# Interleaving the conv half of the mixer's output projection with the GLA head-norm sums and spreads on the tensor engine, plus a rename of the keep-warm counts

A Trainium2 kernel in raw Bass, reviewed for correctness before it was run.

## The reference

~~~python
import jax
import jax.numpy as jnp
from jax import lax
import numpy as np
D_MODEL = 1024
BATCH = 1
SEQ = 512
DEPTH = 2
CHUNK = 64
D_FF = 2816
D_CONV = 512
CONV_WIDTH = 31
GLA_HEADS = 4
GLA_DK = 64
GLA_DV = 128
D_GLA = GLA_HEADS * GLA_DV
D_MIX = D_CONV + D_GLA
GATE_RANK = 16
GATE_TAU = 16.0
N_MOD = 9
EPS = 1e-6
SPLITS = (D_CONV, 2 * D_CONV, 2 * D_CONV + GLA_HEADS * GLA_DK, 2 * D_CONV + 2 * GLA_HEADS * GLA_DK, 2 * D_CONV + 2 * GLA_HEADS * GLA_DK + D_GLA, 2 * D_CONV + 2 * GLA_HEADS * GLA_DK + 2 * D_GLA)
D_IN = SPLITS[-1] + GATE_RANK
kernel_name = 'hybrid_conformer_gla_macaron'
def rmsnorm(x, g):
    xf = x.astype(jnp.float32)
    y = xf * lax.rsqrt(jnp.mean(xf * xf, axis=-1, keepdims=True) + EPS)
    return (y * g.astype(jnp.float32)).astype(x.dtype)
def layernorm(x, g, b):
    xf = x.astype(jnp.float32)
    xc = xf - jnp.mean(xf, axis=-1, keepdims=True)
    y = xc * lax.rsqrt(jnp.mean(xc * xc, axis=-1, keepdims=True) + EPS)
    return (y * g.astype(jnp.float32) + b.astype(jnp.float32)).astype(x.dtype)
def modulate(h, shift, scale):
    return h * (1 + scale) + shift
def swiglu(h, w_in, w_out):
    gate, up = jnp.split(h @ w_in, 2, axis=-1)
    return (jax.nn.silu(gate) * up) @ w_out
def conformer_conv(a, b, w_dw, b_dw, g_ln, b_ln):
    u = a * jax.nn.sigmoid(b)
    u = jnp.pad(u, ((0, 0), (CONV_WIDTH - 1, 0), (0, 0)))
    y = lax.conv_general_dilated(u, w_dw.astype(u.dtype)[:, None, :], window_strides=(1,), padding='VALID', dimension_numbers=('NWC', 'WIO', 'NWC'), feature_group_count=D_CONV)
    return jax.nn.silu(layernorm(y + b_dw, g_ln, b_ln))
def gla(q, k, v, r, glr, w_gate_up, b_gate, g_norm):
    bsz, seq, _ = q.shape
    n = seq // CHUNK
    f32 = jnp.float32
    def heads(t, d):
        return t.astype(f32).reshape(bsz, n, CHUNK, GLA_HEADS, d).transpose(0, 3, 1, 2, 4)
    log_a = jax.nn.log_sigmoid((glr @ w_gate_up + b_gate).astype(f32)) / GATE_TAU
    qh = heads(q, GLA_DK) * (GLA_DK ** -0.5)
    kh = heads(k, GLA_DK)
    vh = heads(v, GLA_DV)
    bc = jnp.cumsum(heads(log_a, GLA_DK), axis=3)
    b_end = bc[:, :, :, -1:, :]
    q_fwd = qh * jnp.exp(bc)
    att_fwd = jnp.einsum('bhnik,bhnjk->bhnij', q_fwd, kh * jnp.exp(-bc))
    att_bwd = jnp.einsum('bhnik,bhnjk->bhnij', qh * jnp.exp(-bc), kh * jnp.exp(bc))
    tri = jnp.tril(jnp.ones((CHUNK, CHUNK), dtype=bool))
    o = jnp.einsum('bhnij,bhnjv->bhniv', jnp.where(tri, att_fwd, att_bwd), vh)
    u = jnp.einsum('bhnjk,bhnjv->bhnkv', kh * jnp.exp(b_end - bc), vh)
    g = jnp.exp(b_end[:, :, :, 0, :])
    def step(state, inp):
        g_c, u_c = inp
        return g_c[..., None] * state + u_c, state
    s0 = jnp.zeros((bsz, GLA_HEADS, GLA_DK, GLA_DV), f32)
    _, s_prev = lax.scan(step, s0, (jnp.moveaxis(g, 2, 0), jnp.moveaxis(u, 2, 0)))
    o = o + jnp.einsum('bhnik,nbhkv->bhniv', q_fwd, s_prev)
    o = o * lax.rsqrt(jnp.mean(o * o, axis=-1, keepdims=True) + EPS) * g_norm.astype(f32)[:, None, None, :]
    o = o.transpose(0, 2, 3, 1, 4).reshape(bsz, seq, D_GLA)
    return (o * jax.nn.silu(r.astype(f32))).astype(q.dtype)
def setup_inputs(seed: int = 0) -> dict:
    key = jax.random.key(seed)
    ks = jax.random.split(key, 26)
    L = DEPTH
    def nrm(k, shape, scale):
        return jax.random.normal(k, shape, jnp.float32) * scale
    return {
        'x': nrm(ks[0], (BATCH, SEQ, D_MODEL), 1.0),
        'c': nrm(ks[1], (BATCH, D_MODEL), 1.0),
        'w_ada': nrm(ks[2], (L, D_MODEL, N_MOD * D_MODEL), 0.5 * D_MODEL ** -0.5),
        'b_ada': nrm(ks[3], (L, N_MOD * D_MODEL), 0.02),
        'g_norm_ffn1': 1.0 + nrm(ks[4], (L, D_MODEL), 0.02),
        'w_ffn1_in': nrm(ks[5], (L, D_MODEL, 2 * D_FF), D_MODEL ** -0.5),
        'w_ffn1_out': nrm(ks[6], (L, D_FF, D_MODEL), D_FF ** -0.5),
        'g_norm_mix': 1.0 + nrm(ks[7], (L, D_MODEL), 0.02),
        'w_in': nrm(ks[8], (L, D_MODEL, D_IN), D_MODEL ** -0.5),
        'w_dw': nrm(ks[9], (L, CONV_WIDTH, D_CONV), CONV_WIDTH ** -0.5),
        'b_dw': nrm(ks[10], (L, D_CONV), 0.02),
        'g_conv_ln': 1.0 + nrm(ks[11], (L, D_CONV), 0.02),
        'b_conv_ln': nrm(ks[12], (L, D_CONV), 0.02),
        'w_gate_up': nrm(ks[13], (L, GATE_RANK, GLA_HEADS * GLA_DK), GATE_RANK ** -0.5),
        'b_gate': nrm(ks[14], (L, GLA_HEADS * GLA_DK), 0.02),
        'g_gla_norm': 1.0 + nrm(ks[15], (L, GLA_HEADS, GLA_DV), 0.02),
        'w_out': nrm(ks[16], (L, D_MIX, D_MODEL), D_MIX ** -0.5),
        'g_norm_ffn2': 1.0 + nrm(ks[17], (L, D_MODEL), 0.02),
        'w_ffn2_in': nrm(ks[18], (L, D_MODEL, 2 * D_FF), D_MODEL ** -0.5),
        'w_ffn2_out': nrm(ks[19], (L, D_FF, D_MODEL), D_FF ** -0.5),
        'g_norm_final': 1.0 + nrm(ks[20], (D_MODEL,), 0.02),
        'w_ada_final': nrm(ks[21], (D_MODEL, 2 * D_MODEL), 0.5 * D_MODEL ** -0.5),
        'b_ada_final': nrm(ks[22], (2 * D_MODEL,), 0.02),
    }
def reference(x, c, w_ada, b_ada, g_norm_ffn1, w_ffn1_in, w_ffn1_out, g_norm_mix, w_in, w_dw, b_dw, g_conv_ln, b_conv_ln, w_gate_up, b_gate, g_gla_norm, w_out, g_norm_ffn2, w_ffn2_in, w_ffn2_out, g_norm_final, w_ada_final, b_ada_final):
    bsz = x.shape[0]
    c_act = jax.nn.silu(c)
    for l in range(DEPTH):
        mod = (c_act @ w_ada[l] + b_ada[l]).reshape(bsz, N_MOD, 1, D_MODEL)
        h = modulate(rmsnorm(x, g_norm_ffn1[l]), mod[:, 0], mod[:, 1])
        x = x + 0.5 * mod[:, 2] * swiglu(h, w_ffn1_in[l], w_ffn1_out[l])
        h = modulate(rmsnorm(x, g_norm_mix[l]), mod[:, 3], mod[:, 4])
        a, b, q, k, v, r, glr = jnp.split(h @ w_in[l], SPLITS, axis=-1)
        y_conv = conformer_conv(a, b, w_dw[l], b_dw[l], g_conv_ln[l], b_conv_ln[l])
        y_gla = gla(q, k, v, r, glr, w_gate_up[l], b_gate[l], g_gla_norm[l])
        x = x + mod[:, 5] * (jnp.concatenate([y_conv, y_gla], axis=-1) @ w_out[l])
        h = modulate(rmsnorm(x, g_norm_ffn2[l]), mod[:, 6], mod[:, 7])
        x = x + 0.5 * mod[:, 8] * swiglu(h, w_ffn2_in[l], w_ffn2_out[l])
    fmod = (c_act @ w_ada_final + b_ada_final).reshape(bsz, 2, 1, D_MODEL)
    return modulate(rmsnorm(x, g_norm_final), fmod[:, 0], fmod[:, 1])
_drawn_inputs = setup_inputs
def setup_inputs(seed=0):
    import zlib
    import numpy as np
    out = dict(_drawn_inputs(seed))
    spreads = {}
    factors = {'g_norm_ffn1': 8.0,
     'g_norm_mix': 6.582,
     'b_dw': 53.677,
     'g_conv_ln': 64.0,
     'b_conv_ln': 64.0,
     'b_gate': 8.0,
     'g_gla_norm': 8.0,
     'g_norm_ffn2': 8.0,
     'g_norm_final': 9.134,
     'b_ada_final': 2.767}
    for name, (base, spread) in spreads.items():
        noise = np.random.default_rng([zlib.crc32(name.encode()), seed]).standard_normal(out[name].shape)
        drawn = base * np.exp(spread * noise) if base else spread * noise
        out[name] = jnp.asarray(drawn.astype(out[name].dtype))
    for name, factor in factors.items():
        out[name] = (out[name] * factor).astype(out[name].dtype)
    return out
~~~

## The kernel before

This version passed the check below.

Parts that the change does not touch are left out, as marked.

~~~python
from contextlib import ExitStack
import concourse.bass as bass
from concourse import mybir
F32 = mybir.dt.float32
F32R = mybir.dt.float32r
U32 = mybir.dt.uint32
ALU = mybir.AluOpType
ACT = mybir.ActivationFunctionType
P = 128
LAYERS = 2
D = 1024
T = 512
DK = D // P
D_FF = 2816
FK = D_FF // P
N_MOD = 9
SQ = 32
EPS = 1e-6
HEADS = 4
CHUNK = 64
NCHUNK = T // CHUNK
TB = T // P
TAPS = 31
HEAD_TAPS = 10
CK = 4
RANK = 16
TAU = 16.0
D_IN = 2576
KU, CU = 4, 256
AHEAD = 4
BLOCKS = D_FF // CU
PAIRS = D // CU
OUT_UNITS = -(-FK // KU)
IN_UNITS = 4 * BLOCKS
FFN_UNITS = IN_UNITS + PAIRS * OUT_UNITS
ZIN_UNITS = 20
MIX_UNITS = ZIN_UNITS + 2 * PAIRS
LAYER_UNITS = 2 * FFN_UNITS + MIX_UNITS
FFN_BASE = (0, FFN_UNITS + MIX_UNITS)
MIX_BASE = FFN_UNITS
ZIN_COLS = (0, 512, 256, 768, 1024, 1280, 1536, 1792, 2048, 2304)
GLR_COL = 2560
assert IN_UNITS % AHEAD == 0 and (PAIRS * OUT_UNITS) % AHEAD == 0 and MIX_UNITS % AHEAD == 0
assert BLOCKS % 2 == 1 and OUT_UNITS * 2 % AHEAD == 0
MIX_OUT = ((0, 0), (1, 0), (0, 1), (1, 1), (2, 0), (2, 1), (3, 0), (3, 1))
ADA_PRE = 2
ADA_SLOTS = 2
ADA_IN = (BLOCKS - 1) // 2
ADA_OUT = PAIRS // 2
assert ADA_IN + 2 * ADA_OUT == N_MOD
def trunk(nc, xT, cT, w_ada, b_adaT, g_normT, w_ffn1_in, w_ffn1_out, w_in, w_glr, w_ffn2_in, w_ffn2_out, w_out,
# ... lines 52 to 57 left out
    with ExitStack() as ctx:
        def sem(name):
            return ctx.enter_context(nc.semaphore(name))
# ... lines 61 to 72 left out
        raw = place("raw", [P, AHEAD, KU, CU])
        w_hi = place("w_hi", [P, AHEAD, KU, CU], F32R)
        w_lo = place("w_lo", [P, AHEAD, KU, CU], F32R)
        ada_raw = place("ada_raw", [P, ADA_SLOTS, D])
        ada_acc = place("ada_acc", [P, D])
        tmp = place("tmp", [P, 3, T])
        ssq = place("ssq", [P, T])
        inv = place("inv", [P, TB])
        ones = place("ones", [P, P])
        eps = place("eps", [P, 1])
        ident = place("ident", [P, P])
        fold = place("fold", [P, SQ])
        ada_part = place("ada_part", [P, D // SQ])
        mask_f = place("mask_f", [P, P])
        mask_b = place("mask_b", [P, P])
        mod = place("mod", [P, N_MOD, DK])
        b_ada = place("b_ada", [P, LAYERS * N_MOD + 2, DK])
        g_norm = place("g_norm", [P, 3 * LAYERS + 1, DK])
        gain = place("gain", [P, DK])
        gate = place("gate", [P, DK])
        c_act = place("c_act", [P, DK])
        shared = top[0]
        ffn_map = [shared]
        g_hi = place("g_hi", [P, FK, T], F32R, ffn_map)
        g_lo = place("g_lo", [P, FK, T], F32R, ffn_map)
        pre_map = [shared]
        pre = place("pre", [P, ADA_PRE, DK, D], F32, pre_map)
        pre_acc = place("pre_acc", [P, D], F32, pre_map)
        mix_map = [shared]
        PAD = TAPS - 1
        glu = place("glu", [P, CK, PAD + T], F32, mix_map)
        conv = place("conv", [P, CK, T], F32, mix_map)
        bc = place("bc", [P, 2, T], F32, mix_map)
        k_bwd = place("k_bwd", [P, 2, T], F32, mix_map)
        k_fwd = place("k_fwd", [P, 2, T], F32, mix_map)
        k_end = place("k_end", [P, 2, T], F32, mix_map)
        q_fwd = place("q_fwd", [P, 2, T], F32, mix_map)
        q_bwd = place("q_bwd", [P, 2, T], F32, mix_map)
        v = place("v", [P, TB, HEADS * P], F32, mix_map)
        att = place("att", [P, HEADS, T], F32, mix_map)
        k_endT = place("k_endT", [P, 2, T], F32, mix_map)
        prod = place("prod", [P, 3, T], F32, [mix_map[0]])
        state = place("state", [P, 2, NCHUNK - 1, P], F32, mix_map)
        r_act = place("r_act", [P, HEADS, T], F32, mix_map)
        inv_o = place("inv_o", [P, HEADS, TB], F32, mix_map)
        end_exp = place("end_exp", [P, 2, NCHUNK], F32, mix_map)
        w_dw = place("w_dw", [P, CK, TAPS], F32, mix_map)
        cols = place("cols", [P, 18], F32, mix_map)
        glr_raw = place("glr_raw", [P, DK, RANK], F32, mix_map)
        glr_w = place("glr_w", [P, DK, 2 * RANK], F32R, mix_map)
        glr = place("glr", [2 * RANK, T], F32, mix_map)
        up_w = place("up_w", [2 * RANK, 2 * P], F32, mix_map)
        restart = place("restart", [P, T], F32, mix_map)
        assert max(ffn_map[0], pre_map[0], mix_map[0]) <= nc.sbuf_usable_end, (ffn_map, pre_map, mix_map)
        b_dw, g_ln, b_ln, b_gate, g_gla = (cols[:, a:b] for a, b in ((0, 4), (4, 8), (8, 12), (12, 14), (14, 18)))
        bank = [ctx.enter_context(nc.psum_tensor(f"bank{i}", [P, T], F32)) for i in range(8)]
        IN_GATE, IN_UP, OUT_A, OUT_B = (0, 1), (2, 3), (4, 5), (6, 7)
        ADA_BANK_IN, ADA_BANK_OUT, STAT, SPREAD, SPARE = 6, 2, 1, 7, 0
        ADA_BANK_PRE = (6, 2)
        PRE_WARM = 8
        WARM_MIX = 2
        WARM = (10, 3, 5)
        w_loaded = [sem(f"w_loaded{s}") for s in range(AHEAD)]
        w_round = sem("w_round")
        w_split = sem("w_split")
        w_used = sem("w_used")
        even_done = sem("even_done")
        par_loaded = sem("par_loaded")
        pre_loaded = [sem(f"pre_loaded{b}") for b in range(ADA_PRE * DK)]
        x_loaded = sem("x_loaded")
        mixp_loaded = sem("mixp_loaded")
        ada_loaded = [sem(f"ada_loaded{s}") for s in range(ADA_SLOTS)]
        ada_mac = sem("ada_mac")
        ada_fold = sem("ada_fold")
        FOLDS = 4
        fold_ready = sem("fold_ready")
        ada_sum = sem("ada_sum")
        mod_ready = sem("mod_ready")
        pre_mac = sem("pre_mac")
        c_ready = sem("c_ready")
        const_ready = sem("const_ready")
        x_ready = sem("x_ready")
        sq_ready = sem("sq_ready")
        ssq_ready = sem("ssq_ready")
        stat_ready = sem("stat_ready")
        rms_root = sem("rms_root")
        rms_step = sem("rms_step")
        spread = sem("spread")
        gain_ready = sem("gain_ready")
        xn_ready = sem("xn_ready")
        h_round = sem("h_round")
        h_ready = sem("h_ready")
        silu_done = sem("silu_done")
        g_ready = sem("g_ready")
        g_round = sem("g_round")
        g_split = sem("g_split")
        gate_ready = sem("gate_ready")
        final_ready = sem("final_ready")
        stored = sem("stored")
        built = sem("built")
        sig_done = sem("sig_done")
        glu_done = sem("glu_done")
        tap_done = {i: sem(f"tap_done{i}") for i in (0, 2, 3)}
        tap_total = {0: TAPS, 2: TAPS, 3: HEAD_TAPS}
        pair_sum = sem("pair_sum")
        sq_sum = sem("sq_sum")
        prod_ready = sem("prod_ready")
        PROD = (TAPS, TAPS - HEAD_TAPS)
        pool_tap = sem("pool_tap")
        glrw_round = sem("glrw_round")
        glrw_split = sem("glrw_split")
        glr_done = sem("glr_done")
        glr_out = sem("glr_out")
        z_done = sem("z_done")
        soft = sem("soft")
        logsig = sem("logsig")
        scanned = sem("scanned")
        diff = sem("diff")
        exps = sem("exps")
        qk_done = sem("qk_done")
        v_out = sem("v_out")
# ... lines 194 to 200 left out
        o_mm = sem("o_mm")
        o_sq = sem("o_sq")
        o_gated = sem("o_gated")
        oss_mm = sem("oss_mm")
        o_root = sem("o_root")
        o_inv = sem("o_inv")
# ... lines 207 to 219 left out
        POOL_TAPS = sum(PROD) - 1
        BUILDS = 4
        CONSTS = 11
        def o_square(h):
            return (q_bwd if h < 2 else k_fwd)[:, h % 2, :]
        def o_tile(h):
# ... lines 226 to 228 left out
        def _(sp):
# ... lines 230 to 236 left out
            def load(unit, slot, src, tiles=KU):
                sp.wait_ge(w_split, unit + 1)
                sp.dma_start(raw[:, slot, 0:tiles, :], src).then_inc(w_loaded[slot], 16)
            def load_block(l, f, base, b, s):
# ... lines 241 to 272 left out
        def _(pool):
# ... lines 274 to 295 left out
            with pool.Fori(0, LAYERS) as l:
                with pool.Fori(0, ADA_IN) as j:
                    load_ada(l * N_MOD + j + ADA_PRE)
                with pool.Fori(0, ADA_OUT) as j:
                    load_ada(l * N_MOD + j + (ADA_PRE + ADA_IN))
                pool.wait_ge(w_used, l * LAYER_UNITS + MIX_BASE)
                pool.dma_start(w_dw[:], w_dwT[:, bass.ds(l, 1), :, :].rearrange("p l c t -> p (l c) t")).then_inc(mixp_loaded, 16)
                pool.dma_start(cols[:], mix_colsT[:, bass.ds(l, 1), :].rearrange("p l c -> p (l c)")).then_inc(mixp_loaded, 16)
# ... lines 304 to 323 left out
        def _(pe):
# ... lines 325 to 328 left out
            def unit(u, slot, banks, rhs_hi, rhs_lo, k0, total):
                pe.wait_ge(w_split, u + 1 + AHEAD)
                for k in range(KU):
                    for m in range(2):
                        mm = three(bank[banks[m]][:], w_hi[:, slot, k, m * P:(m + 1) * P], w_lo[:, slot, k, m * P:(m + 1) * P],
                                   rhs_hi[:, k0 + k, :], rhs_lo[:, k0 + k, :], k0 + k == 0, k0 + k == total - 1)
                mm.then_inc(w_used, 1)
            def unit_as_ready(u, slot, banks, rhs_hi, rhs_lo, k0, total, rounded, split, at, tiles=KU,
                              ends_pair=False):
                pe.wait_ge(w_split, u + 1 + AHEAD)
                for k in range(tiles):
                    first, last = k0 + k == 0, k0 + k == total - 1
                    w = [(w_hi[:, slot, k, m * P:(m + 1) * P], w_lo[:, slot, k, m * P:(m + 1) * P]) for m in range(2)]
                    pe.wait_ge(rounded, at + k + 1)
                    for m in range(2):
                        nc.tensor.matmul(bank[banks[m]][:], w[m][0], rhs_hi[:, k0 + k, :], start=first, stop=False)
                        nc.tensor.matmul(bank[banks[m]][:], w[m][1], rhs_hi[:, k0 + k, :], start=False, stop=False)
                    pe.wait_ge(split, at + k + 1)
                    for m in range(2):
                        mm = nc.tensor.matmul(bank[banks[m]][:], w[m][0], rhs_lo[:, k0 + k, :], start=False, stop=last)
                        if ends_pair and k == tiles - 1 and m == 0:
                            mm.then_inc(even_done, 1)
                mm.then_inc(w_used, 1)
            def unit_by_tile(u, slot, banks, rhs_hi, rhs_lo, k0, tiles=KU):
                pe.wait_ge(w_split, u + 1 + AHEAD)
                for m in range(2):
                    for k in range(tiles):
                        mm = three(bank[banks[m]][:], w_hi[:, slot, k, m * P:(m + 1) * P], w_lo[:, slot, k, m * P:(m + 1) * P],
                                   rhs_hi[:, k0 + k, :], rhs_lo[:, k0 + k, :], False, k == tiles - 1)
                    if m == 0:
                        mm.then_inc(even_done, 1)
                mm.then_inc(w_used, 1)
            def ada_flush(blk, into):
                pe.wait_ge(ada_fold, (blk - ADA_PRE + 1) * FOLDS)
                pe.wait_ge(mod_ready, blk)
                for r in range(P // SQ):
                    mm = nc.tensor.matmul(bank[into][r * SQ:(r + 1) * SQ, 0:DK], fold[:], ada_part[:, r::P // SQ],
                                          start=True, stop=True)
                mm.then_inc(ada_sum, 1)
            def column_sums(into, col, src, first, last):
                for b in range(TB):
                    mm = nc.tensor.matmul(bank[into][:, col + b:col + b + 1], src[:, b * P:(b + 1) * P], ones[:, 0:1],
                                          start=first and b == 0, stop=last, skip_group_check=True)
                return mm
            def along_tokens(into, column):
                for b in range(TB):
                    mm = nc.tensor.matmul(bank[into][:, b * P:(b + 1) * P], column[:, b:b + 1].to_broadcast([P, P]),
                                          ident[:], start=True, stop=True)
                return mm
            def keep_warm(count, into=SPARE):
                for _ in range(count):
                    nc.tensor.matmul(bank[into][:], ones[:].bitcast(F32R), ones[:, 0:1].bitcast(F32R).to_broadcast([P, T]),
                                     start=True, stop=True)
            def mean_squares(n):
                pe.wait_ge(ssq_ready, (n + 1) * DK)
                column_sums(STAT, 0, ssq, True, False)
                pe.wait_ge(sq_ready, (n + 1) * DK)
                column_sums(STAT, 0, tmp[:, 1, :], False, True).then_inc(stat_ready, 1)
            def spread_rms(n):
                pe.wait_ge(rms_step, n + 1)
                along_tokens(SPREAD, inv).then_inc(spread, 1)
            def stat(n):
                pe.wait_ge(x_ready, n * DK + DK - 2)
                keep_warm(WARM[0])
                mean_squares(n)
                keep_warm(WARM[1])
                spread_rms(n)
                keep_warm(WARM[2])
            def ffn(l, f):
                n = l * 3 + 2 * f
                base = l * LAYER_UNITS + FFN_BASE[f]
                done = (l * 2 + f) * FK
                def in_block(b, first, blk=None):
                    if not first:
                        pe.wait_ge(silu_done, done + 2 * b)
                    for c in range(2):
                        if first:
                            unit_as_ready(base + c, c, IN_GATE, h_hi, h_lo, c * KU, DK, h_round, h_ready, n * DK + c * KU)
                        else:
                            unit(base + 4 * b + c, c, IN_GATE, h_hi, h_lo, c * KU, DK)
                    if not first:
                        pe.wait_ge(g_ready, done + 2 * b)
                    for c in range(2):
                        if c == 1 and blk is not None:
                            ada_flush(blk, ADA_BANK_IN)
                        unit(base + 4 * b + 2 + c, 2 + c, IN_UP, h_hi, h_lo, c * KU, DK)
                in_block(0, True)
                with pe.Fori(0, (BLOCKS - 1) // 2) as j:
                    for i in range(2):
                        in_block(2 * j + 1 + i, False, l * N_MOD + j + ADA_PRE if f == 0 and i == 1 else None)
                with pe.Fori(0, PAIRS // 2) as j:
                    for i in range(2):
                        banks = (OUT_A, OUT_B)[i]
                        pe.wait_ge(x_ready, l * 3 * DK + 2 * f * DK + 4 * j + 2 * i + DK - 2)
                        if i == 1:
                            pe.wait_ge(mod_ready, l * N_MOD + ADA_PRE + ADA_IN + f * ADA_OUT)
                        for m in range(OUT_UNITS):
                            q = i * OUT_UNITS + m
                            u, slot = base + IN_UNITS + j * 2 * OUT_UNITS + q, q % AHEAD
                            if i == 0:
                                pe.wait_ge(g_split, done + min(m * KU + KU, FK))
                            if m == OUT_UNITS - 1:
                                if i == 1:
                                    ada_flush(l * N_MOD + j + ADA_PRE + ADA_IN + f * ADA_OUT, ADA_BANK_OUT)
                                unit_by_tile(u, slot, banks, g_hi, g_lo, m * KU, FK - m * KU)
                            else:
                                unit(u, slot, banks, g_hi, g_lo, m * KU, FK)
                stat(n + 1)
            def mixer(l):
                n = l * 3 + 1
                base = l * LAYER_UNITS + MIX_BASE
                for c in range(2):
                    unit_as_ready(base + c, c, (0, 1), h_hi, h_lo, c * KU, DK, h_round, h_ready, n * DK + c * KU)
                for i in range(1, 4):
                    for c in range(2):
                        unit(base + 2 * i + c, (2 * i + c) % AHEAD, (2 * i, 2 * i + 1), h_hi, h_lo, c * KU, DK)
                pe.wait_ge(glrw_split, l + 1)
                pe.wait_ge(glu_done, l * CK + 2)
                for k in range(DK):
                    nc.tensor.matmul(bank[0][0:2 * RANK, :], glr_w[:, k, :], h_hi[:, k, :], start=k == 0, stop=False)
                    mm = nc.tensor.matmul(bank[0][0:2 * RANK, :], glr_w[:, k, :], h_lo[:, k, :], start=False, stop=k == DK - 1)
                mm.then_inc(glr_done, 1)
                for c in range(2):
                    unit(base + 8 + c, c, (2, 3), h_hi, h_lo, c * KU, DK)
                pe.wait_ge(glr_out, l + 1)
                for t in range(2):
                    mm = nc.tensor.matmul(bank[t][:], up_w[:, t * P:(t + 1) * P], glr[:], start=True, stop=True)
# ... lines 456 to 461 left out
                for half in range(2):
                    for c in range(2):
                        pe.wait_ge(w_split, base + 12 + 2 * half + c + 1 + AHEAD)
                        slot = 2 * half + c
                        for tb in range(TB):
                            for k in range(KU):
                                kk = c * KU + k
                                mm = three(bank[vbank[tb]][:, half * CU:(half + 1) * CU],
                                           h_hi[:, kk, tb * P:(tb + 1) * P], h_lo[:, kk, tb * P:(tb + 1) * P],
                                           w_hi[:, slot, k, :], w_lo[:, slot, k, :], kk == 0, kk == DK - 1)
                        mm.then_inc(w_used, 1)
                pe.wait_ge(qk_done, l * 10 + 10)
                for t in range(2):
                    for b in range(TB):
                        mm = nc.tensor.transpose(bank[4 + t][:, b * P:(b + 1) * P], k_end[:, t, b * P:(b + 1) * P], ident[:])
                    mm.then_inc(kT_mm, 1)
                for c in range(2):
                    unit(base + 16 + c, c, (2, 3), h_hi, h_lo, c * KU, DK)
                def scores(h):
# ... lines 481 to 483 left out
                    for kk, qq, into in ((k_fwd, q_fwd, fwd), (k_bwd, q_bwd, bwd)):
                        for b in range(TB):
                            mm = nc.tensor.matmul(bank[into][:, b * P:(b + 1) * P], kk[rows, t, b * P:(b + 1) * P],
                                                  qq[rows, t, b * P:(b + 1) * P], start=True, stop=True)
                    mm.then_inc(att_mm, 1)
                pe.wait_ge(v_out, l * TB + TB)
                scores(0)
                scores(1)
                pe.wait_ge(kT_out, l * 2 + 2)
                unit(base + 18, 2, (4, 5), h_hi, h_lo, 0, DK)
                pe.wait_ge(att_sel, l * 8 + 4)
                scores(2)
                scores(3)
                unit(base + 19, 3, (4, 5), h_hi, h_lo, KU, DK)
                pe.wait_ge(r_out, l * HEADS + 2)
                pe.wait_ge(pair_sum, l + 1)
                nc.tensor.matmul(bank[2][:], ones[:], tmp[:, 0, :], start=True, stop=False)
                pe.wait_ge(tap_done[2], (l + 1) * TAPS)
                nc.tensor.matmul(bank[2][:], ones[:], conv[:, 2, :], start=False, stop=False)
                pe.wait_ge(pool_tap, (l + 1) * POOL_TAPS)
                nc.tensor.matmul(bank[2][:], ones[:], conv[:, 3, :], start=False, stop=True).then_inc(mean_mm, 1)
                def within(h):
                    for b in range(TB):
                        nc.tensor.matmul(bank[h][:, b * P:(b + 1) * P], v[:, b, h * P:(h + 1) * P],
                                         att[:, h, b * P:(b + 1) * P], start=b == 0, stop=False, skip_group_check=True)
                def from_states(h):
                    t, s = h // 2, h % 2
                    rows = slice(CHUNK * s, CHUNK * s + CHUNK)
                    pe.wait_ge(st, (l * 2 + t + 1) * (NCHUNK - 1))
                    for c in range(1, NCHUNK):
                        mm = nc.tensor.matmul(bank[h][:, c * CHUNK:(c + 1) * CHUNK], state[rows, t, c - 1, :],
                                              q_fwd[rows, t, c * CHUNK:(c + 1) * CHUNK], start=False, stop=c == NCHUNK - 1,
                                              skip_group_check=True)
                    mm.then_inc(o_mm, 1)
                pe.wait_ge(att_sel, l * 8 + 8)
                pe.wait_ge(r_out, l * HEADS + HEADS)
                within(0)
                within(1)
                for t in range(2):
                    for odd in range(2):
                        for s in range(2):
                            for b in range(TB - odd):
                                rows = slice(CHUNK * odd, CHUNK * odd + CHUNK)
                                mm = nc.tensor.matmul(
                                    bank[6 - 2 * t + odd][CHUNK * s:CHUNK * s + CHUNK, b * P:(b + 1) * P],
                                    k_endT[rows, t, b * P + CHUNK * s:b * P + CHUNK * s + CHUNK],
                                    v[rows, b, (2 * t + s) * P:(2 * t + s + 1) * P], start=True, stop=True)
                    mm.then_inc(u_mm, 1)
                pe.wait_ge(sq_sum, l * 2 + 2)
                column_sums(3, 0, glu[:, 0, PAD:PAD + T], True, False)
                pe.wait_ge(c_sq, l * CK + CK)
                column_sums(3, 0, glu[:, 3, PAD:PAD + T], False, True).then_inc(var_mm, 1)
                from_states(0)
                keep_warm(WARM_MIX, 7)
                pe.wait_ge(ln_inv, l + 1)
                along_tokens(3, inv).then_inc(ln_spread, 1)
                keep_warm(WARM_MIX, 7)
                from_states(1)
                keep_warm(WARM_MIX, 7)
                within(2)
                from_states(2)
                keep_warm(WARM_MIX, 7)
                pe.wait_ge(ln_done, l * CK + CK)
                within(3)
                from_states(3)
                out = base + ZIN_UNITS
                pe.wait_ge(y_ready, l * DK + CK)
                unit(out, 0, (4, 5), h_hi, h_lo, 0, DK)
                pe.wait_ge(o_gated, l * HEADS + 1)
                for h in range(HEADS):
                    pe.wait_ge(o_sq, l * HEADS + h + 1)
                    mm = column_sums(0, h * TB, o_square(h), h == 0, h == HEADS - 1)
                mm.then_inc(oss_mm, 1)
                pe.wait_ge(w_split, out + 1 + 1 + AHEAD)
                def conv_half(k):
                    for m in range(2):
                        mm = three(bank[6 + m][:], w_hi[:, 1, k, m * P:(m + 1) * P], w_lo[:, 1, k, m * P:(m + 1) * P],
                                   h_hi[:, k, :], h_lo[:, k, :], k == 0, False)
                    return mm
                conv_half(0)
                conv_half(1)
                pe.wait_ge(o_inv, l + 1)
                pe.wait_ge(o_gated, l * HEADS + HEADS)
                for h in range(HEADS):
                    along_tokens(h, inv_o[:, h, :]).then_inc(o_spread, 1)
                conv_half(2)
                conv_half(3).then_inc(w_used, 1)
                unit_as_ready(out + 2, 2, (4, 5), h_hi, h_lo, KU, DK, y_round, y_ready, l * DK + CK,
                              ends_pair=True)
                unit_by_tile(out + 3, 3, (6, 7), h_hi, h_lo, KU)
                unit(out + 4, 0, (0, 1), h_hi, h_lo, 0, DK)
                unit_by_tile(out + 5, 1, (0, 1), h_hi, h_lo, KU)
                unit(out + 6, 2, (2, 3), h_hi, h_lo, 0, DK)
                unit_by_tile(out + 7, 3, (2, 3), h_hi, h_lo, KU)
                stat(n + 1)
            pe.wait_ge(const_ready, CONSTS)
            pe.wait_ge(fold_ready, 1)
            for b, acc in enumerate((pre_acc, ada_acc)):
                if b:
                    mean_squares(0)
                    spread_rms(0)
                pe.wait_ge(pre_mac, (b + 1) * DK)
                for n in range(DK):
                    mm = nc.tensor.matmul(bank[ADA_BANK_PRE[b]][:, n:n + 1], acc[:, n * P:(n + 1) * P], ones[:, 0:1],
                                          start=True, stop=True)
                mm.then_inc(ada_sum, 1)
            keep_warm(PRE_WARM)
            with pe.Fori(0, LAYERS) as l:
                ffn(l, 0)
                mixer(l)
                ffn(l, 1)
        @block.scalar
        def _(act):
            def split(grp, q, tiles=KU, used=True):
                grp, slot = grp + q // AHEAD, q % AHEAD
                act.wait_ge(w_loaded[slot], grp * 16 + 16)
                if used:
                    act.wait_ge(w_used, grp * AHEAD + slot - AHEAD + 1)
                nc.scalar.activation(w_hi[:, slot, 0:tiles, :], raw[:, slot, 0:tiles, :], ACT.Copy).then_inc(w_round, 1)
            def root(n):
                act.wait_ge(stat_ready, n + 1)
                nc.scalar.activation(inv[:], bank[STAT][:, 0:TB], ACT.Sqrt, bias=eps[:, 0:1], scale=1.0 / D).then_inc(rms_root, 1)
            def norm(n, shift):
                for k in range(DK):
                    act.wait_ge(xn_ready, n * DK + k + 1)
                    nc.scalar.activation(h_hi[:, k, :], tmp[:, k % 3, :], ACT.Identity,
                                         bias=mod[:, shift, k:k + 1]).then_inc(h_round, 1)
            def square(m, slot, updates, sums):
                act.wait_ge(x_ready, updates + m + 1)
                act.wait_ge(ssq_ready, sums + m)
                nc.scalar.activation(tmp[:, slot, :], x[:, bass.ds(m, 1), :].rearrange("p k t -> p (k t)"),
                                     ACT.Square).then_inc(sq_ready, 1)
            def ffn(l, f):
                n = l * 3 + 2 * f
                grp = l * (LAYER_UNITS // AHEAD) + FFN_BASE[f] // AHEAD
                done = (l * 2 + f) * FK
                norm(n, 6 * f)
                def in_block(b, first):
                    split(grp + b, AHEAD)
                    split(grp + b, AHEAD + 1)
                    if first:
                        act.wait_ge(h_ready, n * DK + DK)
                    else:
                        act.wait_ge(g_split, done + 2 * b)
                    for i in range(2):
                        nc.scalar.activation(tmp[:, i, :], bank[IN_GATE[i]][:], ACT.Silu).then_inc(silu_done, 1)
                    split(grp + b, AHEAD + 2)
                    split(grp + b, AHEAD + 3)
                    for i in range(2):
                        act.wait_ge(g_ready, done + 2 * b + i + 1)
                        nc.scalar.activation(g_hi[:, bass.ds(2 * b + i, 1), :].rearrange("p k t -> p (k t)"), tmp[:, i, :],
                                             ACT.Copy).then_inc(g_round, 1)
                in_block(0, True)
                with act.Fori(0, (BLOCKS - 1) // 2) as j:
                    for i in range(2):
                        in_block(2 * j + 1 + i, False)
                act.wait_ge(g_split, done + FK)
                with act.Fori(0, PAIRS // 2) as j:
                    for i in range(2):
                        def step(m):
                            q = i * OUT_UNITS + m + AHEAD
                            tiles = FK % KU if q % OUT_UNITS == OUT_UNITS - 1 else KU
                            split(grp + BLOCKS + j * (2 * OUT_UNITS // AHEAD), q, tiles)
                        for m in range(OUT_UNITS - 1):
                            step(m)
                        for t in range(2):
# ... lines 650 to 653 left out
            def mixer(l):
# ... lines 655 to 743 left out
                def square_head(h):
                    act.wait_ge(o_mm, l * HEADS + h + 1)
                    nc.scalar.activation(o_square(h), bank[h][:], ACT.Square).then_inc(o_sq, 1)
                act.wait_ge(var_mm, l + 1)
                nc.scalar.activation(inv[:], bank[3][:, 0:TB], ACT.Sqrt, bias=eps[:, 0:1],
                                     scale=1.0 / (CK * P)).then_inc(ln_root, 1)
                square_head(0)
# ... lines 751 to 754 left out
                for i in range(CK):
                    act.wait_ge(c_act_done, l * CK + i + 1)
                    nc.scalar.activation(h_hi[:, i, :], conv[:, i, :], ACT.Copy).then_inc(y_round, 1)
                for h in range(1, HEADS):
                    square_head(h)
                act.wait_ge(oss_mm, l + 1)
                nc.scalar.activation(inv_o[:].rearrange("p h b -> p (h b)"), bank[0][:, 0:HEADS * TB], ACT.Sqrt,
                                     bias=eps[:, 0:1], scale=1.0 / P).then_inc(o_root, 1)
                step(20)
                for h in range(HEADS):
                    act.wait_ge(o_norm, l * HEADS + h + 1)
                    nc.scalar.activation(h_hi[:, CK + h, :], o_tile(h), ACT.Copy).then_inc(y_round, 1)
                step(21)
# ... lines 768 to 778 left out
            act.wait_ge(x_loaded, 16)
            act.wait_ge(w_split, AHEAD)
            for k in range(DK):
                if k >= 1:
# ... lines 783 to 796 left out
        def _(dve):
            def split(grp, q, tiles=KU):
                grp, slot = grp + q // AHEAD, q % AHEAD
                dve.wait_ge(w_round, grp * AHEAD + slot + 1)
                nc.vector.tensor_tensor(w_lo[:, slot, 0:tiles, :], raw[:, slot, 0:tiles, :],
                                        w_hi[:, slot, 0:tiles, :].bitcast(F32), ALU.subtract).then_inc(w_split, 1)
            def add_slice(blk, k):
                dve.wait_ge(ada_loaded[k % ADA_SLOTS], ((blk - ADA_PRE) * (DK // ADA_SLOTS) + k // ADA_SLOTS) * 16 + 16)
# ... lines 805 to 859 left out
            def ffn(l, f):
# ... lines 861 to 898 left out
                with dve.Fori(0, PAIRS // 2) as j:
                    blk = l * N_MOD + j + ADA_PRE + ADA_IN + f * ADA_OUT
                    for i in range(2):
# ... lines 902 to 909 left out
                        for t in range(2):
# ... lines 911 to 913 left out
                            else:
                                dve.wait_ge(w_used, l * LAYER_UNITS + FFN_BASE[f] + IN_UNITS + (2 * j + i + 1) * OUT_UNITS)
                            update(m, (OUT_A, OUT_B)[i][t], gate[:, bass.ds(m, 1)])
                            add_squares(t, (n + 1) * DK + m)
# ... lines 918 to 921 left out
            def mixer(l):
# ... lines 923 to 994 left out
                def select(mask, heads, banks):
                    for h, b in zip(heads, banks):
                        where = mask[:].bitcast(U32).rearrange("p (o i) -> p o i", o=1).to_broadcast([P, TB, P])
                        nc.vector.copy_predicated(att[:, h, :].rearrange("p (b i) -> p b i", i=P), where,
                                                  bank[b][:].rearrange("p (b i) -> p b i", i=P)).then_inc(att_sel, 1)
# ... lines 1000 to 1002 left out
                def states(t):
                    dve.wait_ge(u_mm, l * 2 + t + 1)
                    for c in range(NCHUNK - 1):
# ... lines 1006 to 1012 left out
                        ins.then_inc(st, 1)
                dve.wait_ge(att_mm, l * HEADS + 2)
                conv_taps(2, 24, 25)
                select(mask_f, (0, 1), (6, 0))
# ... lines 1017 to 1021 left out
                step(18)
                dve.wait_ge(att_mm, l * HEADS + HEADS)
                clear(ssq[:])
                select(mask_f, (2, 3), (6, 0))
# ... lines 1026 to 1045 left out
                for i in range(CK):
                    dve.wait_ge(y_round, l * DK + i + 1)
                    nc.vector.tensor_tensor(h_lo[:, i, :], conv[:, i, :], h_hi[:, i, :].bitcast(F32), ALU.subtract).then_inc(y_ready, 1)
                for h in range(HEADS):
                    dve.wait_ge(o_sq, l * HEADS + h + 1)
                    nc.vector.scalar_tensor_tensor(o_tile(h), bank[h][:], g_gla[:, h:h + 1], r_act[:, h, :], ALU.mult,
                                                   ALU.mult).then_inc(o_gated, 1)
                dve.wait_ge(o_root, l + 1)
                nc.vector.reciprocal(inv_o[:], inv_o[:]).then_inc(o_inv, 1)
                step(20)
                for h in range(HEADS + 1):
                    if h < HEADS:
                        dve.wait_ge(o_spread, l * HEADS + h + 1)
                        nc.vector.tensor_tensor(o_tile(h), o_tile(h), bank[h][:], ALU.mult).then_inc(o_norm, 1)
                    if h:
# ... lines 1061 to 1065 left out
                for p_, steps in enumerate(((22,), (23,), (24, 25), (26, 27))):
                    for u in steps[:-1]:
                        step(u)
                    for t in range(2):
# ... lines 1070 to 1072 left out
                        else:
                            dve.wait_ge(w_used, l * LAYER_UNITS + MIX_BASE + steps[-1] + 1)
                        update(m, (4, 6, 0, 2)[p_] + t, mod[:, 5, m:m + 1])
                        add_squares(t, (n + 1) * DK + m)
# ... lines 1077 to 1084 left out
            nc.vector.memset(gain[:, 0:1], 0.0).then_inc(x_ready, DK)
            nc.vector.memset(tmp[:, 1, :], 0.0).then_inc(w_split, AHEAD)
            dve.wait_ge(ada_mac, ADA_SLOTS)
            dve.wait_ge(w_split, AHEAD)
            dve.wait_ge(c_ready, 1)
            for b, acc in enumerate((pre_acc, ada_acc)):
# ... lines 1091 to 1121 left out
def kernel(**inputs):
# ... lines 1123 to 1127 left out
    L = LAYERS
# ... lines 1129 to 1148 left out
    for name, z in laid.items():
        z = np.ascontiguousarray(z)
        arrays[f"in_{name}"] = z
        args.append(nc.dram_tensor(f"in_{name}", z.shape, mb.dt.from_np(z.dtype), kind="ExternalInput").ap())
    args.append(nc.dram_tensor("out_T", (D, T), F32, kind="ExternalOutput").ap())
# ... lines 1154 to 1157 left out
~~~

## The change

The mixer's output projection for column pair 1 has a half that needs only the convolution features. It used to run in two blocks around the GLA head normalisation. Its four k-steps are now threaded between the per-head column sums and the per-head spreads, so the tensor engine has matmuls to run while ScalarE finishes squares and VectorE gates and normalises heads. The three warm-up constants are gathered in one line as `WARM_PRE`, `WARM_MIX` and `WARM_NORM`.

~~~diff
--- before.py
+++ after.py
@@ -128,11 +128,9 @@
         bank = [ctx.enter_context(nc.psum_tensor(f"bank{i}", [P, T], F32)) for i in range(8)]
         IN_GATE, IN_UP, OUT_A, OUT_B = (0, 1), (2, 3), (4, 5), (6, 7)
         ADA_BANK_IN, ADA_BANK_OUT, STAT, SPREAD, SPARE = 6, 2, 1, 7, 0
         ADA_BANK_PRE = (6, 2)
-        PRE_WARM = 8
-        WARM_MIX = 2
-        WARM = (10, 3, 5)
+        WARM_PRE, WARM_MIX, WARM_NORM = 8, 2, (10, 3, 5)
         w_loaded = [sem(f"w_loaded{s}") for s in range(AHEAD)]
         w_round = sem("w_round")
         w_split = sem("w_split")
         w_used = sem("w_used")
@@ -388,13 +386,13 @@
                 pe.wait_ge(rms_step, n + 1)
                 along_tokens(SPREAD, inv).then_inc(spread, 1)
             def stat(n):
                 pe.wait_ge(x_ready, n * DK + DK - 2)
-                keep_warm(WARM[0])
+                keep_warm(WARM_NORM[0])
                 mean_squares(n)
-                keep_warm(WARM[1])
+                keep_warm(WARM_NORM[1])
                 spread_rms(n)
-                keep_warm(WARM[2])
+                keep_warm(WARM_NORM[2])
             def ffn(l, f):
                 n = l * 3 + 2 * f
                 base = l * LAYER_UNITS + FFN_BASE[f]
                 done = (l * 2 + f) * FK
@@ -548,27 +546,29 @@
                 from_states(3)
                 out = base + ZIN_UNITS
                 pe.wait_ge(y_ready, l * DK + CK)
                 unit(out, 0, (4, 5), h_hi, h_lo, 0, DK)
-                pe.wait_ge(o_gated, l * HEADS + 1)
-                for h in range(HEADS):
-                    pe.wait_ge(o_sq, l * HEADS + h + 1)
-                    mm = column_sums(0, h * TB, o_square(h), h == 0, h == HEADS - 1)
-                mm.then_inc(oss_mm, 1)
-                pe.wait_ge(w_split, out + 1 + 1 + AHEAD)
                 def conv_half(k):
                     for m in range(2):
                         mm = three(bank[6 + m][:], w_hi[:, 1, k, m * P:(m + 1) * P], w_lo[:, 1, k, m * P:(m + 1) * P],
                                    h_hi[:, k, :], h_lo[:, k, :], k == 0, False)
                     return mm
-                conv_half(0)
-                conv_half(1)
+                pe.wait_ge(o_gated, l * HEADS + 1)
+                pe.wait_ge(w_split, out + 1 + 1 + AHEAD)
+                for h in range(HEADS):
+                    pe.wait_ge(o_sq, l * HEADS + h + 1)
+                    mm = column_sums(0, h * TB, o_square(h), h == 0, h == HEADS - 1)
+                    if h == HEADS - 1:
+                        mm.then_inc(oss_mm, 1)
+                    if h % 2:
+                        conv_half(h // 2)
                 pe.wait_ge(o_inv, l + 1)
                 pe.wait_ge(o_gated, l * HEADS + HEADS)
                 for h in range(HEADS):
                     along_tokens(h, inv_o[:, h, :]).then_inc(o_spread, 1)
-                conv_half(2)
-                conv_half(3).then_inc(w_used, 1)
+                    if h % 2:
+                        mm = conv_half(2 + h // 2)
+                mm.then_inc(w_used, 1)
                 unit_as_ready(out + 2, 2, (4, 5), h_hi, h_lo, KU, DK, y_round, y_ready, l * DK + CK,
                               ends_pair=True)
                 unit_by_tile(out + 3, 3, (6, 7), h_hi, h_lo, KU)
                 unit(out + 4, 0, (0, 1), h_hi, h_lo, 0, DK)
@@ -586,9 +586,9 @@
                 for n in range(DK):
                     mm = nc.tensor.matmul(bank[ADA_BANK_PRE[b]][:, n:n + 1], acc[:, n * P:(n + 1) * P], ones[:, 0:1],
                                           start=True, stop=True)
                 mm.then_inc(ada_sum, 1)
-            keep_warm(PRE_WARM)
+            keep_warm(WARM_PRE)
             with pe.Fori(0, LAYERS) as l:
                 ffn(l, 0)
                 mixer(l)
                 ffn(l, 1)
~~~

## The check

The check is the build for the chip, then a run in the instruction-level simulator with its race detector on. The run must end, and the outputs must be finite and agree with the reference within bounds. The ways it can end:

A. it passes
B. a data race: two accesses to the same memory (SBUF, PSUM or DRAM) that nothing orders, a PSUM bank conflict among them
C. a semaphore race: a wait that different increments can meet, or an increment or clear that is not ordered with a wait and can change what the wait sees
D. deadlock or hang: instructions wait on each other for ever, whether the build finds the cycle, the simulator stops, or the run times out
E. NaN or inf turns up in an output or on the way
F. wrong values: finite, but they differ from the reference by more than the check allows
G. a read of memory that was never written or still holds another tile's data, or an access out of bounds
H. the build refuses the kernel: no space, an operand or instruction that the hardware rules do not allow, or a check of the builder such as low-precision accumulation
I. the chip stops the program with an error

## The review, before the run

The change only reorders the tensor-engine stream in `mixer`, so each moved wait, increment and matmul needs a check.

**Earlier `w_split` wait (deadlock), the place that deserves least trust.** `pe.wait_ge(w_split, out + 1 + 1 + AHEAD)` now stands before the sums that post `oss_mm`. ScalarE runs `step(20)` only after `act.wait_ge(oss_mm, l + 1)`. If unit 21 of the mixer were split by step 20, the engines would block each other.
- Splits run AHEAD = 4 units early. FFN block b splits `split(grp + b, AHEAD)`, and FFN entry expects four units already split. The mixer's steps 0 to 27 must therefore cover units 4 to 31, so step(u) splits unit u+4.
- Unit 21 comes from step 17. In layer 0, base = 68 and out = 88, so the wait is for 94: 4 initial plus units 0 to 89, and 89 is base+21.
- VectorE runs `step(18)` before its `y_ready` loop. PE has already passed `pe.wait_ge(y_ready, l * DK + CK)`, so the count is at least 95 and the moved wait cannot block. Layer 1 adds 164 to both sides.

**Other waits.** The `o_sq` waits for h = 1 to 3 depend on ScalarE's `square_head`, which waits only for `o_mm`, posted earlier by `from_states`. `o_inv` needs `o_root`, which needs `oss_mm`. PE has no wait between the spreads, so `o_spread` cannot stall.

**Increments.**
- `oss_mm` rides the last `column_sums` matmul at h = 3, before `conv_half(1)`. The post stands under `if h == HEADS - 1`, so there is one increment per layer.
- In the second loop `mm` is assigned only from `conv_half`, last from `conv_half(3)`. `mm.then_inc(w_used, 1)` therefore marks the end of the last read of slot 1, and unit 25 cannot overwrite the slot early.
- `o_spread` still gets four increments per layer, one for each completed head.

**k order.** `h // 2` gives 0 and 1, then `2 + h // 2` gives 2 and 3. All four run once in the old order. `k == 0` starts banks 6 and 7, and `unit_by_tile(out + 3, 3, (6, 7), ...)` continues them. The sums are unchanged.

**PSUM bank 0.** The first column sum follows `o_gated >= l*HEADS+1` and `o_sq >= l*HEADS+1`, so both readers of head 0 are done. The group stays open while conv matmuls run, but they write banks 6 and 7. The Trainium skill's PSUM page says a starting matmul clears written-bits only in its own bank, so no partial sum is lost. `along_tokens(0, ...)` overwrites bank 0 only after `o_inv`, which follows ScalarE's read.

**PSUM banks 1 to 3.** The spreads follow all four `o_sq` counts and `o_gated >= l*HEADS+HEADS`. VectorE reads bank h only after its own `o_spread`.

**PSUM banks 6 and 7.** `conv_half(0)` may now run before heads 2 and 3 are squared. Those squares read banks 2 and 3 and write `k_fwd`. The last earlier readers of 6 and 7 were the score selection (`att_sel`) and the states (`st`), both waited for well before. The warm-up matmuls in bank 7 are PE's own.

**SBUF.** `conv_half` reads `h_hi` and `h_lo` tiles 0 to 3, complete at `y_ready >= l*DK+4`. ScalarE writes tiles 4 to 7 while the spreads run, which are disjoint. `inv_o` is not rewritten until the next layer's `oss_mm`.

**Rename and limits.** Every visible use of `PRE_WARM` and `WARM[...]` changed with identical values. Shapes, dtypes and matmul count are unchanged. No new memory is read and no arithmetic differs, so NaN or drift has no new source.

Chances: A 95%, B 1.5%, C 0.5%, D 1.5%, E 0.2%, F 0.5%, G 0.3%, H 0.4%, I 0.1%.

Forecast: A

## The result

The version passed the check.

## Which parts matter

Each of these was run through the same check:

- the change without its part at lines 552 to 557 (from `pe.wait_ge(o_gated, l * HEADS + 1)`) of the kernel before: failed with a data race ("PsumBankConflict: PSUM bank conflict (core 0): Activation READ(bank0) and the earlier PE WRITE(bank0) both use PSUM bank 0, partitions 0-31, and nothing orders them: the earlier instruction is PE instruction #2455 and engine Activation is only synchronized with PE instructions through #2447. Two engines may not access one 2048-byte PSUM bank within the same 32-partition quadrant at the same time, reads included and whether or not their bytes overlap (here partitions 0-127 on PE and 0-127 on Activation): the bank is one single-ported RAM per partition and")
- the change without its part at lines 563 to 564 (from `conv_half(0)`) of the kernel before: deadlocked ("DeadlockException: Deadlock detected! / simulate(): machine quiescent with 7 timeline(s) still parked — deadlock: /   core 0 I-3354: parked on SemWait { wait: SyncWait { sync_type: semaphore, id: 189, ant_name: Some("o_inv"), wait_mode: sem_ge_reg, wait_value: None, wait_reg: Some("PE_tmp_2683") }, receive_overhead_ns: 12 }")
- the change without its part at lines 569 to 570 (from `conv_half(2)`) of the kernel before: passed the check

## Why

The change moves work inside one in-order engine stream. It holds because every count keeps its value and every bank keeps its order.

**Column sums in bank 0, and `oss_mm`.** PE writes bank 0 after `pe.wait_ge(o_gated, l * HEADS + 1)` and `o_sq` for head 0, so VectorE and ScalarE have finished with that head's output. ScalarE's Sqrt reads the bank after `act.wait_ge(oss_mm, l + 1)`. PE overwrites it with `along_tokens` only after `o_inv`, which follows `o_root`. This needs exactly one set of sums per layer.

Two runs bracket that. With the old block at lines 552 to 557 kept, the new loop still follows it, so the sums are issued twice. The first copy posts `oss_mm`, and the second writes bank 0 with nothing ordering it after ScalarE's read. The tool reports that pair: "Activation READ(bank0) and the earlier PE WRITE(bank0)".

With the old block deleted and `conv_half(0)`, `conv_half(1)` kept, there are no sums and no post. In code order PE reaches `pe.wait_ge(o_inv, l + 1)`. VectorE sits at `dve.wait_ge(o_root, l + 1)`, ahead of the reciprocal that posts `o_inv`. ScalarE sits at `act.wait_ge(oss_mm, l + 1)`, ahead of the Sqrt that posts `o_root`. Nothing is left to post `oss_mm`, and the run stopped with a waiter parked on `o_inv`. The two parts are therefore one move and must go together.

**The earlier `w_split` wait.** It now stands before the sums, while ScalarE runs `step(20)` only after `oss_mm`. In layer 0 the base is 68 and `out` is 88, so the wait asks for 94: the initial 4 plus units 0 to 89. If step u splits unit u + 4 of the mixer, as the FFN's `split(grp + b, AHEAD)` suggests, unit 89 comes from step 17. VectorE has `step(18)` ahead of the `y_ready` increments that PE has already waited for, so the count is reached without `oss_mm`. Asking for a unit split by step 20 there would close a cycle: PE before `oss_mm`, ScalarE behind it. That slip was not run.

**The open group in bank 0.** Conv matmuls now run between the sums of heads 1 and 2. They start banks 6 and 7, and a start clears written-bits only in its own bank. The sums of heads 2 and 3 keep their place in the group.

**Releasing weight slot 1.** `mm.then_inc(w_used, 1)` follows the second loop, where `mm` is assigned only by `mm = conv_half(2 + h // 2)`. The increment lands on the last read of the slot. Had the assignment been dropped, `mm` would still be a column-sum matmul, not the last read of the slot. That slip was not run.

**The second interleave.** With lines 569 to 570 as before, the check still passed. Placing `conv_half(2)` and `conv_half(3)` among the spreads or after them is equally correct. The k order stays 0, 1, 2, 3 in banks 6 and 7 either way.

The runs do not isolate the moved `w_split` wait, the `o_gated` wait or the `o_sq` waits. Nor do they show whether the new order is faster. The body of the mixer's `step` is not visible, so its unit numbering is inferred.

## On a chip

A pass says nothing about whether the interleaving shortens the tensor engine's idle gaps or keeps its clock up; the Trainium skill's page on TensorE makes that depend on recent activity, and no timing is shown. Bank conflicts like the one reported in the partial run raise an error on the chip and can return wrong data, according to the skill's PSUM page.

## The review in hindsight

The forecast was right. Two steps decided it: counting `w_split` to 94 against the splits already done when PE passes `y_ready`, and checking that "there is one increment per layer" of `oss_mm`. The partial runs confirm how much hangs on the second: doubling the sums gave a bank conflict, and removing them gave a deadlock.

One statement is wrong as written: "`inv_o` is not rewritten until the next layer's `oss_mm`". `inv_o` is placed in `mix_map`, which starts at the same `shared` offset as `g_hi` and `g_lo`. By the sizes in the `place` calls, packed back to back, it starts 77280 bytes into that region, while the two FFN buffers span 90112. The second FFN of the same layer therefore overwrites it. This is harmless, because those writes follow FFN matmuls that PE issues after the spreads, but the reason given was not the real one.

## What to carry to other kernels

When a block is moved within one engine's stream, treat the removal and the insertion as one unit: the runs show that a duplicate post lets a reader in while the bank is written again, and a missing post parks the whole chain. Where a wait moves ahead of a post, count what that wait needs and check that none of it is produced behind the post. Where matmuls are threaded into an open accumulation group, check that those with `start=True` write other banks, or other 32-partition quadrants of the same bank.
